# Paired gate/up weight loads in the expert stream, with a four-row feature layout

A Trainium2 kernel in raw Bass, reviewed for correctness before it was run.

## The reference

~~~python
import jax, jax.numpy as jnp
from jax import lax
import numpy as np
D_MODEL = 1024
BATCH = 1
SEQ = 256
DEPTH = 1
DEC_BATCH = 8
DEC_SEQ = 1
PAST_LEN = 2048
PAGE_SIZE = 128
N_META = 16
RET_HEADS = 4
RET_DK = 128
RET_DV = 256
RET_QK = RET_HEADS * RET_DK
RET_V = RET_HEADS * RET_DV
CHUNK = 128
LEAD_PAD = (-N_META) % CHUNK
ROPE_BASE = 10000.0
POOL_WINDOWS = (2, 4, 8, 16)
POOL_GROUPS = 4
POOL_GROUP_DIM = D_MODEL // 8
POOL_WIDTH = POOL_GROUPS * POOL_GROUP_DIM
POOL_BUF = max(POOL_WINDOWS) - 1
N_EXPERTS = 32
TOP_K = 4
D_FF = D_MODEL
SWIGLU_LIMIT = 7.0
SWIGLU_ALPHA = 1.702
MOE_BLOCK = 128
EPS = 1e-6
IN_WIDTHS = (RET_QK, RET_QK, RET_V, RET_V, POOL_WIDTH, D_MODEL, D_MODEL)
IN_TOTAL = sum(IN_WIDTHS)
IN_SPLITS = tuple(int(s) for s in np.cumsum(IN_WIDTHS)[:-1])
kernel_name = "gated_retention_pool_moe_step"
def rmsnorm(x, g):
    xf = x.astype(jnp.float32)
    y = xf * lax.rsqrt(jnp.mean(xf * xf, axis=-1, keepdims=True) + EPS)
    return (y * g.astype(jnp.float32)).astype(x.dtype)
def rotary(x, pos):
    d = x.shape[-1]
    inv = jnp.power(ROPE_BASE, -jnp.arange(0, d, 2, dtype=jnp.float32) / d)
    ang = pos[:, None] * inv[None, :]
    cos, sin = jnp.cos(ang), jnp.sin(ang)
    x1, x2 = x[..., : d // 2], x[..., d // 2:]
    return jnp.concatenate([x1 * cos - x2 * sin, x2 * cos + x1 * sin], axis=-1)
def retention(q, k, v, S0, chunk):
    B, H, T, dk = q.shape
    dv = v.shape[-1]
    nc = T // chunk
    log_g = jnp.log1p(-jnp.exp2(-5.0 - jnp.arange(H, dtype=jnp.float32)))
    i = jnp.arange(chunk, dtype=jnp.float32)
    diff = i[:, None] - i[None, :]
    mask = jnp.where(diff[None] >= 0, jnp.exp(jnp.maximum(diff, 0.0)[None] * log_g[:, None, None]), 0.0)
    q_dec = jnp.exp((i + 1.0)[None, :] * log_g[:, None])
    k_dec = jnp.exp((chunk - 1.0 - i)[None, :] * log_g[:, None])
    c_dec = jnp.exp(chunk * log_g)
    def to_chunks(a):
        return a.reshape(B, H, nc, chunk, a.shape[-1]).transpose(2, 0, 1, 3, 4)
    def step(S, xs):
        qc, kc, vc = xs
        scores = jnp.einsum('bhid,bhjd->bhij', qc, kc) * mask
        intra = jnp.einsum('bhij,bhjv->bhiv', scores, vc)
        cross = jnp.einsum('bhid,bhdv->bhiv', qc * q_dec[..., None], S)
        S_new = S * c_dec[:, None, None] + jnp.einsum('bhjd,bhjv->bhdv', kc * k_dec[..., None], vc)
        return S_new, intra + cross
    S_fin, o = lax.scan(step, S0, (to_chunks(q), to_chunks(k), to_chunks(v)))
    o = o.transpose(1, 2, 0, 3, 4).reshape(B, H, T, dv)
    return o, S_fin
def pool_mix(p, prev, pos0):
    B, T, W = p.shape
    ext = jnp.concatenate([prev.astype(p.dtype), p], axis=1)
    extf = ext.astype(jnp.float32)
    cs = jnp.concatenate([jnp.zeros((B, 1, W), jnp.float32), jnp.cumsum(extf, axis=1)], axis=1)
    pos = pos0 + jnp.arange(T, dtype=jnp.int32)
    outs = []
    for gi, w in enumerate(POOL_WINDOWS):
        sl = slice(gi * POOL_GROUP_DIM, (gi + 1) * POOL_GROUP_DIM)
        hi = cs[:, POOL_BUF + 1: POOL_BUF + 1 + T, sl]
        lo = cs[:, POOL_BUF + 1 - w: POOL_BUF + 1 - w + T, sl]
        cnt = jnp.minimum(pos + 1, w).astype(jnp.float32)
        outs.append((hi - lo) / cnt[None, :, None])
    pooled = jnp.concatenate(outs, axis=-1) - p.astype(jnp.float32)
    return pooled, ext[:, -POOL_BUF:]
def mixer(u, S0, pool_prev, pos0, lead_pad, chunk, w_in, ret_gn, pool_w, pool_scale,
          w_ret_branch, w_pool_branch, w_out):
    B, T, _ = u.shape
    proj = jnp.einsum('btd,de->bte', u, w_in)
    q, k, v, g, p, ga, gb = jnp.split(proj, IN_SPLITS, axis=-1)
    def heads(a, d):
        return a.reshape(B, T, RET_HEADS, d).transpose(0, 2, 1, 3).astype(jnp.float32)
    pos = (pos0 + jnp.arange(T, dtype=jnp.int32)).astype(jnp.float32)
    qh = rotary(heads(q, RET_DK), pos)
    kh = rotary(heads(k, RET_DK), pos) * (RET_DK ** -0.5)
    vh = heads(v, RET_DV)
    if lead_pad:
        padw = ((0, 0), (0, 0), (lead_pad, 0), (0, 0))
        qh, kh, vh = jnp.pad(qh, padw), jnp.pad(kh, padw), jnp.pad(vh, padw)
    o, S_new = retention(qh, kh, vh, S0.astype(jnp.float32), chunk)
    o = o[:, :, lead_pad:].transpose(0, 2, 1, 3)
    mu = jnp.mean(o, axis=-1, keepdims=True)
    var = jnp.mean(jnp.square(o - mu), axis=-1, keepdims=True)
    o = (o - mu) * lax.rsqrt(var + EPS) * ret_gn.astype(jnp.float32).reshape(RET_HEADS, RET_DV)
    o = o.reshape(B, T, RET_V).astype(u.dtype)
    ya = jnp.einsum('btc,cd->btd', jax.nn.silu(g) * o, w_ret_branch)
    pooled, pool_new = pool_mix(p, pool_prev, pos0)
    pooled = pooled.astype(u.dtype).reshape(B, T, POOL_GROUPS, POOL_GROUP_DIM)
    pooled = jnp.einsum('btgc,gce->btge', pooled, pool_w).reshape(B, T, POOL_WIDTH) * pool_scale
    yb = jnp.einsum('btc,cd->btd', pooled, w_pool_branch)
    merged = jax.nn.sigmoid(ga) * ya + jax.nn.sigmoid(gb) * yb
    return jnp.einsum('btd,de->bte', merged, w_out), S_new.astype(S0.dtype), pool_new
def moe(x, w_router, b_router, w_gate_up, b_gate_up, w_down, b_down):
    B, T, D = x.shape
    xt = x.reshape(B * T, D)
    NT = B * T
    NA = NT * TOP_K
    logits = jnp.einsum('td,de->te', xt, w_router).astype(jnp.float32) + b_router.astype(jnp.float32)
    top_val, top_idx = lax.top_k(logits, TOP_K)
    gates = jax.nn.softmax(top_val, axis=-1)
    flat_e = top_idx.reshape(-1)
    order = jnp.argsort(flat_e)
    sorted_e = flat_e[order]
    counts = jnp.bincount(flat_e, length=N_EXPERTS)
    padded = ((counts + MOE_BLOCK - 1) // MOE_BLOCK) * MOE_BLOCK
    pad_end = jnp.cumsum(padded)
    pad_start = pad_end - padded
    start = jnp.cumsum(counts) - counts
    dest = pad_start[sorted_e] + jnp.arange(NA, dtype=jnp.int32) - start[sorted_e]
    NB = (NA + MOE_BLOCK - 1) // MOE_BLOCK + N_EXPERTS
    row_tok = jnp.full((NB * MOE_BLOCK,), NT, jnp.int32).at[dest].set((order // TOP_K).astype(jnp.int32))
    block_e = jnp.minimum(jnp.searchsorted(pad_end, jnp.arange(NB, dtype=pad_end.dtype) * MOE_BLOCK, side='right'),
                          N_EXPERTS - 1)
    x_pad = jnp.concatenate([xt, jnp.zeros((1, D), xt.dtype)], axis=0)
    def expert_block(args):
        tok, e = args
        xb = x_pad[tok]
        h = jnp.einsum('rd,df->rf', xb, w_gate_up[e]) + b_gate_up[e]
        gate = jnp.minimum(h[:, :D_FF], SWIGLU_LIMIT)
        up = jnp.clip(h[:, D_FF:], -SWIGLU_LIMIT, SWIGLU_LIMIT)
        glu = gate * jax.nn.sigmoid(gate * SWIGLU_ALPHA)
        return jnp.einsum('rf,fd->rd', (up + 1.0) * glu, w_down[e]) + b_down[e]
    out_buf = lax.map(expert_block, (row_tok.reshape(NB, MOE_BLOCK), block_e)).reshape(NB * MOE_BLOCK, D)
    y_sorted = out_buf[dest]
    g_sorted = gates.reshape(-1)[order].astype(y_sorted.dtype)
    y = jnp.zeros((NT, D), y_sorted.dtype).at[order // TOP_K].add(y_sorted * g_sorted[:, None])
    return y.reshape(B, T, D).astype(x.dtype)
def setup_inputs(seed: int = 0) -> dict:
    key = jax.random.key(seed)
    ks = jax.random.split(key, 24)
    f32 = jnp.float32
    nrm = lambda k, shape, s: jax.random.normal(k, shape, f32) * s
    return {
        "x_prompt": nrm(ks[0], (BATCH, SEQ, D_MODEL), 1.0),
        "x_sample": nrm(ks[1], (DEC_BATCH, DEC_SEQ, D_MODEL), 1.0),
        "state_ret": nrm(ks[2], (DEPTH, DEC_BATCH, RET_HEADS, RET_DK, RET_DV), 0.5),
        "state_pool": nrm(ks[3], (DEPTH, DEC_BATCH, POOL_BUF, POOL_WIDTH), 1.0),
        "meta_tokens": nrm(ks[4], (N_META, D_MODEL), 1.0),
        "norm_mix": 1.0 + nrm(ks[5], (DEPTH, D_MODEL), 0.05),
        "w_in": nrm(ks[6], (DEPTH, D_MODEL, IN_TOTAL), D_MODEL ** -0.5),
        "ret_gn": 1.0 + nrm(ks[7], (DEPTH, RET_V), 0.05),
        "pool_w": nrm(ks[8], (DEPTH, POOL_GROUPS, POOL_GROUP_DIM, POOL_GROUP_DIM), POOL_GROUP_DIM ** -0.5),
        "pool_scale": 1.0 + nrm(ks[9], (DEPTH, POOL_WIDTH), 0.05),
        "w_ret_branch": nrm(ks[10], (DEPTH, RET_V, D_MODEL), RET_V ** -0.5),
        "w_pool_branch": nrm(ks[11], (DEPTH, POOL_WIDTH, D_MODEL), POOL_WIDTH ** -0.5),
        "w_out": nrm(ks[12], (DEPTH, D_MODEL, D_MODEL), D_MODEL ** -0.5),
        "norm_ffn": 1.0 + nrm(ks[13], (DEPTH, D_MODEL), 0.05),
        "w_router": nrm(ks[14], (DEPTH, D_MODEL, N_EXPERTS), D_MODEL ** -0.5),
        "b_router": nrm(ks[15], (DEPTH, N_EXPERTS), 0.01),
        "w_gate_up": nrm(ks[16], (DEPTH, N_EXPERTS, D_MODEL, 2 * D_FF), D_MODEL ** -0.5),
        "b_gate_up": nrm(ks[17], (DEPTH, N_EXPERTS, 2 * D_FF), 0.02),
        "w_down": nrm(ks[18], (DEPTH, N_EXPERTS, D_FF, D_MODEL), D_FF ** -0.5),
        "b_down": nrm(ks[19], (DEPTH, N_EXPERTS, D_MODEL), 0.02),
        "norm_final": 1.0 + nrm(ks[20], (D_MODEL,), 0.05),
    }
def reference(x_prompt, x_sample, state_ret, state_pool, meta_tokens, norm_mix, w_in, ret_gn, pool_w,
              pool_scale, w_ret_branch, w_pool_branch, w_out, norm_ffn, w_router, b_router, w_gate_up,
              b_gate_up, w_down, b_down, norm_final):
    B = x_prompt.shape[0]
    meta = jnp.broadcast_to(meta_tokens.astype(x_prompt.dtype)[None], (B, N_META, D_MODEL))
    hp = jnp.concatenate([meta, x_prompt], axis=1)
    hs = x_sample
    S0_p = jnp.zeros((B, RET_HEADS, RET_DK, RET_DV), state_ret.dtype)
    P0_p = jnp.zeros((B, POOL_BUF, POOL_WIDTH), x_prompt.dtype)
    rs_p, ps_p, rs_s, ps_s = [], [], [], []
    for l in range(DEPTH):
        mix_args = (w_in[l], ret_gn[l], pool_w[l], pool_scale[l], w_ret_branch[l], w_pool_branch[l], w_out[l])
        moe_args = (w_router[l], b_router[l], w_gate_up[l], b_gate_up[l], w_down[l], b_down[l])
        mp, Sp, Pp = mixer(rmsnorm(hp, norm_mix[l]), S0_p, P0_p, 0, LEAD_PAD, CHUNK, *mix_args)
        hp = hp + mp
        hp = hp + moe(rmsnorm(hp, norm_ffn[l]), *moe_args)
        ms, Ss, Ps = mixer(rmsnorm(hs, norm_mix[l]), state_ret[l], state_pool[l], PAST_LEN, 0, hs.shape[1],
                           *mix_args)
        hs = hs + ms
        hs = hs + moe(rmsnorm(hs, norm_ffn[l]), *moe_args)
        rs_p.append(Sp); ps_p.append(Pp); rs_s.append(Ss); ps_s.append(Ps)
    y_prompt = rmsnorm(hp[:, N_META:], norm_final)
    y_sample = rmsnorm(hs, norm_final)
    ret_state_prompt = jnp.stack(rs_p)
    pool_state_prompt = jnp.stack(ps_p)
    ret_state_sample = jnp.stack(rs_s)
    pool_state_sample = jnp.stack(ps_s)
    return (y_prompt, y_sample, ret_state_prompt, pool_state_prompt, ret_state_sample, pool_state_sample)
_drawn_inputs = setup_inputs
def setup_inputs(seed=0):
    import zlib
    import numpy as np
    out = dict(_drawn_inputs(seed))
    spreads = {}
    factors = {'b_gate_up': 5.648, 'b_down': 6.54}
    for name, (base, spread) in spreads.items():
        noise = np.random.default_rng([zlib.crc32(name.encode()), seed]).standard_normal(out[name].shape)
        drawn = base * np.exp(spread * noise) if base else spread * noise
        out[name] = __import__('jax').numpy.asarray(drawn.astype(out[name].dtype))
    for name, factor in factors.items():
        out[name] = (out[name] * factor).astype(out[name].dtype)
    return out
~~~

## The kernel before

This version passed the check below.

Parts that the change does not touch are left out, as marked.

~~~python
from contextlib import ExitStack
import numpy as np
import concourse.bass as bass
from concourse import mybir
F32 = mybir.dt.float32
F32R = mybir.dt.float32r
I32 = mybir.dt.int32
U32 = mybir.dt.uint32
ALU = mybir.AluOpType
ACT = mybir.ActivationFunctionType
AX = mybir.AxisListType
P = 128
D = 1024
KD = D // P
WARM = 6
NPR, NS, NM = 256, 8, 16
NT = NPR + NS
NA = NT + NM
H, DK, DV = 4, 128, 256
PG = 4
WINDOWS = (2, 4, 8, 16)
PBUF = 15
NE = 32
TOPK = 4
CAP = 64
NPASS = -(-NT // CAP)
NPAIR = NE // 2
ALPHA, LIMIT = 1.702, 7.0
EPS = 1e-6
PAST = 2048
FAR = 4096.0
UNIT = 2048
SLOT = 2 * UNIT
RING = 8
RING_EARLY = 6
KC = KD // 2
HEAD = [(0, "gu", k) for k in range(KC)] + [(1, "gu", k) for k in range(KC)]
DOWN = [(0, "dn", q) for q in range(KC)]
BODY = [(0, "gu", k) for k in range(KC)] + DOWN + [(1, "gu", k) for k in range(KC)]
LAST = HEAD + DOWN + [(1, "dn", q) for q in range(KC)]
PASS = len(HEAD) + (NPAIR - 2) * len(BODY) + len(LAST)
assert PASS % RING == 0 and 2 * len(BODY) % RING == 0 and NPAIR % 2 == 0
BIAS_AT = 9
ADDS = KD * (NPAIR - 1)
GATHERS = NPAIR + 1
V0, K0, Q0, P0, G0, GA0, GB0 = 0, 8, 12, 16, 20, 28, 36
PROJ = [*range(8, 16), *range(4, 8), *range(0, 4), *range(24, 28), *range(16, 24), *range(28, 36), *range(36, 44)]
N_IN = len(PROJ)
T_POOL, T_YB, T_YA, T_OUT, T_END = 44, 48, 56, 64, 72
AUX_BANKS = {}
AUX_AFTER = {n: [] for n in range(-1, T_END)}
def _aux(after, name, banks):
    AUX_BANKS[name] = banks
    AUX_AFTER[after].append(name)
# ... lines 55 to 73 left out
AUX = [a for n in range(-1, T_END) for a in AUX_AFTER[n]]
AUX_AT = {a: i for i, a in enumerate(AUX)}
# ... lines 76 to 81 left out
CHUNKS = ([("in", n) for n in range(0, N_IN, 2)] + [("pb", c) for c in range(2)]
          + [("ret", c) for c in range(4)] + [("out", c) for c in range(4)])
MIX_SLOTS = 4
C_PB = N_IN // 2
C_RET, C_OUT = C_PB + 2, C_PB + 6
# ... lines 87 to 89 left out
ROOT_AFTER = {21: 0, 23: 1, 34: 2}
CONST = {}
# ... lines 92 to 97 left out
N_CONST = _o + (-_o) % 4
EARLY = CONST["before"][0]
N_KEPT = CONST["cos"][0]
def constants():
# ... lines 102 to 129 left out
    put("fold", np.tile(np.eye(NE), (P // NE, 1)))
# ... lines 131 to 134 left out
CHUNK_DEC = [float(np.exp(np.float32(P) * g)) for g in log_decay()]
STEP_DEC = [float(np.exp(g)) for g in log_decay()]
def build(nc, ins, outs):
# ... lines 138 to 140 left out
    with ExitStack() as ctx:
        def sem(name):
            return ctx.enter_context(nc.semaphore(name))
        mixer_only = ExitStack()
        def sb(name, n, dt=F32, where=ctx):
            return where.enter_context(nc.sbuf_tensor(name, [P, n], dt))
        def msb(name, n):
            return sb(name, n, F32, mixer_only)
        ring = sb("ring", RING_EARLY * SLOT)
        def slot(s):
            if s < RING_EARLY:
                return ring[:, s * SLOT:(s + 1) * SLOT]
# ... lines 153 to 241 left out
        mixer_only.close()
        late_ring = sb("late_ring", (RING - RING_EARLY) * SLOT)
        x_T = sb("x_T", KD * P).rearrange("p (k j c) -> p k j c", k=KD, j=2)
        act_T = sb("act_T", 2 * KD * CAP).rearrange("p (j k c) -> p j k c", j=2, k=KD)
# ... lines 246 to 259 left out
        y_rows = y_squares
        act_last = out_sq.rearrange("p (j k c) -> p j k c", j=2, k=KD)
        psum = ctx.enter_context(nc.psum_tensor("psum", [P, 8, 512], F32))
        def banks(a, n=1):
            return psum[:, a:a + n].rearrange("p b c -> p (b c)")
        def y_tok(t):
            return banks((0, 2, 6)[t], 2)
        Y_HALVES = [(n, t) for n in range(2) for t in (0, 1, 2)]
        x_in = [sem(f"x_in{t}") for t in range(3)]
        ident_in, consts_in, rows_in, hist_in, misc_in, final_in = (
            sem(n) for n in ("ident_in", "consts_in", "rows_in", "hist_in", "misc_in", "final_in"))
        wmix_in = [sem(f"wmix_in{s}") for s in range(MIX_SLOTS)]
        state_in = [sem(f"state_in{s}") for s in range(4)]
        state_out = [sem(f"state_out{s}") for s in range(4)]
        expert_in = [sem(f"expert_in{s}") for s in range(RING)]
        stored, y_out = sem("stored"), sem("y_out")
        cleared, sq_done, rms_done, rstd_ready, rstd_turned = (
            sem(n) for n in ("cleared", "sq_done", "rms_done", "rstd_ready", "rstd_turned"))
        params_turned, params_ready, x_turned, u_ready, kept = (
            sem(n) for n in ("params_turned", "params_ready", "x_turned", "u_ready", "kept"))
        norm_in, norm_turned, norm_ready, few_turned, raw_scaled, few_scaled, first_half_in = (
            sem(n) for n in ("norm_in", "norm_turned", "norm_ready", "few_turned", "raw_scaled", "few_scaled",
                             "first_half_in"))
        tile_done, act_took, dve_took = sem("tile_done"), sem("act_took"), sem("dve_took")
        aux_done, aux_took, roped = sem("aux_done"), sem("aux_took"), sem("roped")
        pooled_ready, k_only_ready, k_meta_ready, few_cleared = (
            sem(n) for n in ("pooled_ready", "k_only_ready", "k_meta_ready", "few_cleared"))
        outer_read, o_s_ready, ret_out = sem("outer_read"), sem("o_s_ready"), sem("ret_out")
        spread_ready, spread_rooted = sem("spread_ready"), sem("spread_rooted")
        zeroed = sem("zeroed")
        y_squared, y_turned, xn_ready, router_ready, totals_done = (
            sem(n) for n in ("y_squared", "y_turned", "xn_ready", "router_ready", "totals_done"))
        squares_summed = sem("squares_summed")
        parts_done, parts_took = sem("parts_done"), sem("parts_took")
# ... lines 294 to 296 left out
        dve_step, act_step, pool_step = sem("dve_step"), sem("act_step"), sem("pool_step")
        used, half_done = sem("used"), sem("half_done")
        one_hot_ready, pair_hot_ready, gated_ready, gathered, x_ready = (
            sem(n) for n in ("one_hot_ready", "pair_hot_ready", "gated_ready", "gathered", "x_ready"))
# ... lines 301 to 311 left out
        y_whole, y_kept, y_returned, y_restored = (sem(n) for n in ("y_whole", "y_kept", "y_returned", "y_restored"))
        ffn_in, b_gu_in, gates_ready = (sem(n) for n in ("ffn_in", "b_gu_in", "gates_ready"))
        y_full, y_sq, y_summed, y_weighted, y_rms, y_rstd, y_ready, y_s_ready = (
            sem(n) for n in ("y_full", "y_sq", "y_summed", "y_weighted", "y_rms", "y_rstd", "y_ready", "y_s_ready"))
        class Steps:
            def __init__(self, eng, s):
                self.eng, self.s, self.n, self.base = eng, s, 0, 0
            def __call__(self, ins):
                self.n += 1
                ins.then_inc(self.s, 1)
                return ins
            def wait(self):
                self.eng.wait_ge(self.s, self.n + self.base)
        def wait_taken(eng, n):
            if n < T_YB:
                eng.wait_ge(act_took, n + 1)
            else:
                eng.wait_ge(dve_took, n - T_YB + 1)
        TILES = ((0, P), (P, P), (2 * P, NS))
        gu_w = ins["w_gate_up"].rearrange("l e (k p i) f -> (l e) p k (i f)", p=P, i=2)
        dn_w = ins["w_down"].rearrange("l e (k p i) f -> (l e) p k (i f)", p=P, i=4)
        def chunk_slot(chunks, c, b=0):
            return (c if chunks is HEAD else len(HEAD) + b * len(BODY) + c) % RING
        def chunk_number(r, chunks, p, c):
            if chunks is HEAD:
                return PASS * r + c
            return PASS * r + len(BODY) * (p - 1) + len(HEAD) + c
        def chunk_there(r, chunks, p, c, b=0):
            before = c if chunks is HEAD else len(HEAD) + b * len(BODY) + c
            whole = 16 * (PASS // RING) * r + 16 * (before // RING + 1)
            if chunks is HEAD:
                return whole
            return whole + 16 * len(BODY) // RING * (p - b - 1)
        def load_chunk(sp, chunks, p, c, b=0):
            j, part, k = chunks[c]
            s = chunk_slot(chunks, c, b)
            if part == "gu":
                e = 2 * (0 if chunks is HEAD else p) + j
                src = gu_w[bass.ds(e, 1), :, k, :].rearrange("a p f -> p (a f)")
                sp.dma_start(slot(s), src).then_inc(expert_in[s], 16)
                return
            e, h = 2 * (p - 1 + j) + k % 2, k // 2
            if chunks is not LAST:
                src = dn_w[bass.ds(e, 1), :, h, :].rearrange("a p f -> p (a f)")
                sp.dma_start(slot(s), src).then_inc(expert_in[s], 16)
                return
            final = c == len(LAST) - 1
            for i, n in [(i, 1) for i in range(4)] if final else ((0, 2), (2, 2)):
                for x in range(2):
                    to = chunk_slot(chunks, c - 1 + x, b)
                    src = dn_w[bass.ds(e - 1 + x, 1), :, h, i * D:(i + n) * D].rearrange("a p f -> p (a f)")
                    sp.dma_start(slot(to)[:, i * D:(i + n) * D], src).then_inc(
                        expert_in[to] if i == 0 else last_in[i - 1] if final else later_in[2 * j + h], 16)
        block = ctx.enter_context(nc.Block())
        @block.sync
        def _(sp):
            w_in = ins["w_in"].rearrange("l (k p) n -> p (l k) n", p=P)
            w_pb = ins["w_pool_branch"].rearrange("l (k p) n -> p (l k) n", p=P)
            w_ret = ins["w_ret_branch"].rearrange("l (k p) n -> p (l k) n", p=P)
            w_out = ins["w_out"].rearrange("l (k p) n -> p (l k) n", p=P)
            for t in range(2):
                sp.dma_start(tok[:, t, :], x_prompt[0, t * P:(t + 1) * P, :]).then_inc(x_in[t], 16)
# ... lines 374 to 376 left out
            def mix_chunk(i):
# ... lines 378 to 382 left out
                if kind == "in":
# ... lines 384 to 386 left out
                    if i == 0:
                        sp.dma_start(dst[:, 0:KD // 2], src[:, 0:KD // 2]).then_inc(first_half_in, 16)
                        dst, src = dst[:, KD // 2:], src[:, KD // 2:]
                elif kind == "pb":
                    src = w_pb[:, :, c * 512:c * 512 + 512]
                    dst = dst.rearrange("p (k n) -> p k n", k=PG)
                else:
                    src = (w_ret if kind == "ret" else w_out)[:, :, c * 256:c * 256 + 256]
                    dst = dst.rearrange("p (k n) -> p k n", k=KD)
                sp.dma_start(dst, src).then_inc(wmix_in[s], 16)
            for i in range(C_PB):
                mix_chunk(i)
                if i == MIX_SLOTS - 1:
                    sp.dma_start(mix_consts[:, :], ins["consts"][:, N_KEPT:]).then_inc(consts_in, 16)
                    sp.dma_start(consts[:, EARLY:], ins["consts"][:, EARLY:N_KEPT]).then_inc(consts_in, 16)
                if i == MIX_SLOTS + 3:
                    sp.wait_ge(u_ready, KD)
                if i in (MIX_SLOTS + 3, MIX_SLOTS + 5):
                    load_chunk(sp, HEAD, None, (i - MIX_SLOTS - 3) // 2)
            sp.wait_ge(o_s_ready, 1)
            for s in range(4):
                sp.wait_ge(state_out[s], 32)
            sp.wait_ge(stored, 16 * 3)
            for s in range(2, 4):
                load_chunk(sp, HEAD, None, s)
            for i in range(C_PB, len(CHUNKS)):
                mix_chunk(i)
            sp.wait_ge(dve_took, T_OUT - T_YB)
            for s in range(RING_EARLY, RING):
                load_chunk(sp, HEAD, None, s)
            for s in range(2):
                sp.wait_ge(tile_done, last_tile(len(CHUNKS) - MIX_SLOTS + 2 * s + 1) + 1)
                load_chunk(sp, HEAD, None, 4 + s)
            def stream(r, chunks, p, b=0):
                for c in range(len(chunks)):
                    if chunks is LAST and chunks[c][1] == "dn" and chunks[c][2] % 2 == 0:
                        continue
                    sp.wait_ge(used, chunk_number(r, chunks, p, c) - RING + 1)
                    load_chunk(sp, chunks, p, c, b)
            with sp.Fori(1, NPAIR - 1, 2) as p:
                for b in range(2):
                    stream(0, BODY, p + b, b)
            sp.wait_ge(passes_ready, 1)
            passes = sp.value_load(passes_i[0:1, 0:1], min_val=1, max_val=NPASS)
            stream(0, LAST, NPAIR - 1)
            with sp.If(passes > 1):
                with sp.Fori(1, NPASS) as r:
                    with sp.If(passes > r):
                        stream(r, HEAD, None)
                        with sp.Fori(1, NPAIR - 1, 2) as p:
                            for b in range(2):
                                stream(r, BODY, p + b, b)
                        stream(r, LAST, NPAIR - 1)
            sp.wait_ge(y_first_ready, 1)
            sp.dma_start(y_prompt[0, 0:P, :], normed[:, 0, :]).then_inc(y_out, 16)
            sp.wait_ge(y_s_ready, 1)
            sp.dma_start(y_sample.rearrange("b s d -> (b s) d"), normed[0:NS, 2, :]).then_inc(y_out, 16)
            sp.wait_ge(y_out, 16 * 3)
            sp.wait_ge(stored, 16 * 3)
# ... lines 446 to 449 left out
        def _(pool):
            step = Steps(pool, pool_step)
            nc.gpsimd.memset(small[:, 0:4], 1.0).then_inc(cleared, 1)
            nc.gpsimd.memset(y_sums, 0.0).then_inc(zeroed, 1)
            nc.gpsimd.memset(tok[:, 2, :], 0.0).then_inc(cleared, 1)
            nc.gpsimd.memset(place[:, :, :], FAR).then_inc(zeroed, 1)
            nc.gpsimd.memset(k_few[:, :], 0.0).then_inc(few_cleared, 1)
            nc.gpsimd.memset(q_only[:, :, :, :], 0.0).then_inc(few_cleared, 1)
            pool.wait_ge(wmix_in[0], 16)
            bg = ins["b_gate_up"].rearrange("l e (m p) -> (l e m) p", p=4 * P)
            pool.dma_start(rows[:, P:5 * P], bg).then_inc(b_gu_in, 16)
            pool.dma_start(hist[0:NS * PBUF, :], state_pool.rearrange("l b t c -> (l b t) c")).then_inc(hist_in, 16)
            pool.wait_ge(wmix_in[MIX_SLOTS - 1], 16)
            for b in range(4):
                pool.dma_start(state_s[:, b], state_ret[0, b].rearrange("h d v -> d h v")).then_inc(state_in[b], 16)
            pool.dma_start(pool_w, ins["pool_w"].rearrange("l g c e -> c (l g) e")).then_inc(misc_in, 16)
            pool.dma_start(w_router, ins["w_router"].rearrange("l (k p) e -> p (l k) e", p=P)).then_inc(misc_in, 16)
            pool.dma_start(b_router[:, :], ins["b_router"].broadcast_to([P, NE])).then_inc(misc_in, 16)
            pool.dma_start(ffn_pairs.rearrange("p (k i) -> p k i", i=2),
                           ins["norm_ffn"].rearrange("l (k p i) -> p (l k) i", p=P, i=2)).then_inc(ffn_in, 16)
            pool.dma_start(pool_sample[0, :, 0:PBUF - 1, :], state_pool[0, :, 1:PBUF, :]).then_inc(stored, 16)
            def only_k(b):
                if b >= 2:
                    pool.wait_ge(aux_done, AUX_AT[("outer", b - 2)] + 1)
                nc.gpsimd.tensor_scalar(k_only[:, b % 2], k_few, const("of_row")[:, b:b + 1], None,
                                        ALU.mult).then_inc(k_only_ready, 1)
            pool.wait_ge(consts_in, 32)
            pool.wait_ge(aux_took, AUX_AT[("k", 3)] + 1)
            nc.gpsimd.tensor_scalar(k_meta, k_few, const("meta_dec"), None, ALU.mult).then_inc(k_meta_ready, 1)
            only_k(0)
            only_k(1)
            n = NM + NPR
            for g, w in enumerate(WINDOWS):
                pool.wait_ge(act_took, P0 + g + 1)
                src, lag = p_ext[:, g], 1
                for i in range(g + 1):
                    dst = win[:, i % 2]
                    step(nc.gpsimd.tensor_tensor(dst[:, 2 * lag - 1:n], src[:, 2 * lag - 1:n],
                                                 src[:, lag - 1:n - lag], ALU.add))
                    step.wait()
                    src, lag = dst, 2 * lag
                step(nc.gpsimd.tensor_scalar(src[:, NM:n], src[:, NM:n], 1.0 / w, None, ALU.mult))
                pool.wait_ge(aux_took, AUX_AT[("hist",)] + 1)
                step(nc.gpsimd.tensor_tensor(hist_sum[:, g], hist_sum[:, g], p_s[:, g], ALU.add))
                step.wait()
                step(nc.gpsimd.tensor_scalar(hist_sum[:, g], hist_sum[:, g], 1.0 / w, None, ALU.mult))
                step(nc.gpsimd.tensor_tensor(pooled[:, g, 0:NPR], src[:, NM:n], p_ext[:, g, NM:n], ALU.subtract))
                step.wait()
                nc.gpsimd.tensor_tensor(pooled[:, g, NPR:NT], hist_sum[:, g], p_s[:, g],
# ... lines 499 to 522 left out
            pool.wait_ge(aux_done, AUX_AT[("z_s",)] + 1)
            nc.gpsimd.memset(normed[:, 2, :], 0.0).then_inc(zeroed, 1)
            pool.wait_ge(chosen_ready, 1)
            pool.wait_ge(xn_ready, 3)
            pool.dma_start(b_dn[0:NE, :], ins["b_down"].rearrange("l e d -> (l e) d")).then_inc(bias_in, 16)
            pool.dma_start(w_final[:, :], ins["norm_final"].rearrange("(a d) -> a d", a=1).broadcast_to([P, D])).then_inc(
                final_in, 16)
        @block.tensor
        def _(pe):
            mm = pe.matmul
            def aux(a):
# ... lines 534 to 577 left out
                elif kind == "o":
                    c = a[1]
                    before = ("s_meta",) if c == 0 else ("s_next", 0)
                    pe.wait_ge(aux_took, max(AUX_AT[("score", c)], AUX_AT[before]) + 1)
                    for h in range(H):
                        o = banks(bank, 2)[:, h * DV:(h + 1) * DV]
# ... lines 584 to 732 left out
            for t, (c0, n) in enumerate(TILES):
                for d in range(KD):
                    last = pe.transpose(banks((4, 6, 0)[t], 2)[0:n, d * P:(d + 1) * P], y_T[:, d, c0:c0 + n], ident)
                last.then_inc(y_turned, 1)
            def keep_busy(bank, n):
# ... lines 738 to 740 left out
            pe.wait_ge(chosen_ready, 1)
            before = const("before")
            mm(psum[:, 2, 0:3 * NE], before, chosen.rearrange("p t e -> p (t e)"), start=True, stop=False)
            mm(psum[:, 2, NE:3 * NE].rearrange("p (t e) -> p t e", t=2), ones, chosen[:, 0:1].broadcast_to([P, 2, NE]),
               start=False, stop=False)
            mm(psum[:, 2, 2 * NE:3 * NE], ones, chosen[:, 1], start=False, stop=True).then_inc(placed, 1)
            keep_busy(3, 1)
            def count_tokens():
                for t in range(3):
                    last = mm(psum[:, 3, 0:NE], ones, chosen[:, t], start=t == 0, stop=t == 2)
                last.then_inc(totals_done, 1)
            def use_gate_up(r, chunks, p, c, j, half, b=0):
                k = chunks[c][2]
                e = 2 * p + j
                s = chunk_slot(chunks, c, b)
                if half == 0:
                    if k % 2 == 0:
                        if chunks is HEAD and j == 1:
                            pe.wait_ge(x_second_ready, 2 * r + 1 + k // 2)
                        else:
                            pe.wait_ge(x_ready, 2 * GATHERS * r + e + 1 + j + k // 2)
                    pe.wait_ge(expert_in[s], chunk_there(r, chunks, p, c, b))
                order = [(i, n) for n in range(2) for i in range(2)] if k == KC - 1 else [(i, n) for i in range(2)
                                                                                          for n in range(2)]
                for i, n in order[2 * half:2 * half + 2]:
                    x = x_T[:, 2 * k + i, 1 - j]
                    gate, up = (slot(s)[:, i * UNIT + a + n * 512:i * UNIT + a + (n + 1) * 512] for a in (0, D))
                    first, final = k == 0 and i == 0, k == KC - 1 and i == 1
                    mm(psum[0:CAP, 2 * j + n], x, gate, start=first, stop=final)
                    last = mm(psum[CAP:P, 2 * j + n], x, up, start=first, stop=final)
                    if final and n == 0:
                        last.then_inc(half_done, 1)
                if half == 1:
                    last.then_inc(used, 1)
            def down_rows(slots, hidden, h, i, n):
                for j in range(2):
                    w = slot(slots[j])[:, i * D + n * 512:i * D + (n + 1) * 512]
                    last = mm(psum[j * CAP:(j + 1) * CAP, 4 + n], hidden[:, j, 4 * h + i], w, start=h == 0 and i == 0,
                              stop=h == 1 and i == 3)
                if h == 1 and i == 3 and n == 0:
                    last.then_inc(down_half, 1)
                return last
            def down_there(r, chunks, p, c, b=0):
                slots = [chunk_slot(chunks, c + j, b) for j in range(2)]
                for j in range(2):
                    pe.wait_ge(expert_in[slots[j]], chunk_there(r, chunks, p, c + j, b))
                return slots
            def use_down(r, chunks, p, c, b=0):
                slots = down_there(r, chunks, p, c, b)
                h = chunks[c][2] // 2
                order = [(i, n) for n in range(2) for i in range(4)] if h else [(i, n) for i in range(4)
                                                                              for n in range(2)]
                for i, n in order:
                    last = down_rows(slots, act_T, h, i, n)
                last.then_inc(used, 2)
            def use_last_down(r, c, hidden, piece):
                p = NPAIR - 1
# ... lines 798 to 801 left out
                else:
                    slots = [chunk_slot(LAST, c + x) for x in range(2)]
                    if 2 * j + h < 3:
                        pe.wait_ge(later_in[2 * j + h], 32 * r + 32)
                if j == 1 and h == 0 and piece == 0:
                    for n in range(2):
                        pe.wait_ge(out_split, 2 * NPAIR * r + 2 * p + n)
                        for i in range(2):
                            last = down_rows(slots, hidden, h, i, n)
                else:
                    for i in (2 * piece, 2 * piece + 1):
                        if j == 1 and h == 1 and i > 0:
                            pe.wait_ge(last_in[i - 1], 32 * r + 32)
                        for n in range(2):
                            last = down_rows(slots, hidden, h, i, n)
                if piece == 1:
                    last.then_inc(used, 2)
            def hold_clock(r):
                pe.wait_ge(zeros_ready, r + 1)
                mm(psum[:, 0], one_hot[:, 0].rearrange("p j c -> p (j c)"), consts[:, 0:512], start=False, stop=False)
            def turn_hidden(r, p, j):
                for m in range(KD):
                    if m % 4 == 0:
                        pe.wait_ge(raw_ready, 2 * NE * r + 4 * p + 2 * j + 1 + m // 4)
                    f0 = m // 4 * 4 * P + m % 4
                    last = pe.transpose(psum[:, 6 + m // 4, (m % 4) * P:(m % 4 + 1) * P],
                                        h_raw[:, j, f0:f0 - m % 4 + 4 * P:4], ident)
                last.then_inc(hidden_turned, 1)
            def gather(r, g, half, bank, part=None):
                blocks = range(4 * half, 4 * half + 4) if part is None else range(4 * half + 2 * part, 4 * half + 2 * part + 2)
                if half == 0 and part != 1:
                    pe.wait_ge(one_hot_ready, GATHERS * r + g + 1)
                for k in blocks:
                    d0 = k // 2 * 2 * P + k % 2
                    for t in range(3):
                        last = mm(psum[:, bank + half, (k % 4) * P:(k % 4 + 1) * P],
                                  normed[:, t, d0:d0 - k % 2 + 2 * P:2],
                                  one_hot[:, t].rearrange("p j c -> p (j c)"), start=t == 0, stop=t == 2)
                if part != 0:
                    last.then_inc(gathered, 1)
            def turn_gates(r):
                pe.wait_ge(gates_ready, r + 1)
                for t, (c0, n) in enumerate(TILES):
                    last = pe.transpose(psum[0:NE, 3, c0:c0 + n], gates[0:n, t], ident[0:n, 0:n])
                last.then_inc(gates_turned, 1)
            def turn_gated(r, p, bank):
                pe.wait_ge(gated_ready, NPAIR * r + p + 1)
                for t in range(3):
                    last = pe.transpose(psum[:, bank, t * P:(t + 1) * P], gated[:, t].rearrange("p j c -> p (j c)"), ident)
                last.then_inc(gated_turned, 1)
            def scatter(r, s, tiles, bias=False):
                for d in tiles:
# ... lines 854 to 882 left out
            def one_pass(r, known=None):
                if known is None:
                    pe.wait_ge(xn_ready, 3)
                gather(r, 0, 0, 4)
                if known is None:
# ... lines 888 to 1005 left out
        def _(act_e):
            step = Steps(act_e, act_step)
            A = nc.scalar.activation
            act_e.dma_start(consts[:, 0:EARLY], ins["consts"][:, 0:EARLY]).then_inc(ident_in, 16)
            for o, name, n in ((0, "norm_mix", 8), (8, "ret_gn", 8), (16, "pool_scale", 4), (20, "norm_ffn", 8)):
                act_e.dma_start(rows[o:o + n, 0:P], ins[name].rearrange("l (a p) -> (l a) p", p=P)).then_inc(
                    rows_in if o else norm_in, 16)
            act_e.wait_ge(cleared, 1)
            step(A(small[:, 1:2], small[:, 0:1], ACT.Sqrt))
            act_e.wait_ge(norm_ready, 1)
            for k in range(KD):
                act_e.wait_ge(x_turned, k // 2 * 2 + 2)
                A(x_raw[:, k, 0:NPR], psum[:, 4 + k // 2, (k % 2) * NPR:(k % 2 + 1) * NPR], ACT.Copy,
                  scale=norm_mix[:, k:k + 1]).then_inc(raw_scaled, 1)
            act_e.wait_ge(ident_in, 16)
            act_e.wait_ge(sq_done, 1)
            A(rms, sumsq[:, 0:3], ACT.Sqrt, bias=const("eps")[:, 0:1]).then_inc(rms_done, 1)
            for n in range(T_YB):
# ... lines 1024 to 1052 left out
                else:
                    g = n - T_POOL
                    last = A(pooled[:, g], ps[:, 0:NT], ACT.Copy, scale=pool_scale[:, g:g + 1])
                last.then_inc(act_took, 1)
                if n in ROOT_AFTER:
                    i = ROOT_AFTER[n]
                    heads = 1 if i == 2 else H
                    act_e.wait_ge(spread_ready, i + 1)
                    A(spread[:, 0:heads], moments[:, 0:heads, 1], ACT.Sqrt, bias=const("eps")[:, 0:1]).then_inc(
                        spread_rooted, 1)
            A(small[:, 1:2], small[:, 0:1], ACT.Sqrt)
            act_e.wait_ge(parts_done, 1)
            nc.scalar.copy(logit_parts[:, :], psum[:, 7, 0:NT]).then_inc(parts_took, 1)
            act_e.wait_ge(squares_summed, 1)
            A(rms, psum[:, 3, 3 * NE:3 * NE + 3], ACT.Sqrt, bias=const("eps")[:, 0:1], scale=1.0 / D).then_inc(rms_done, 1)
            act_e.wait_ge(zeroed, 6)
            act_e.wait_ge(rstd_ready, 2)
            for t, (_, n) in enumerate(TILES):
                act_e.wait_ge(y_turned, t + 1)
                A(normed[0:n, t], banks((4, 6, 0)[t], 2)[0:n], ACT.Copy, scale=rstd[0:n, t:t + 1]).then_inc(xn_ready, 1)
            def exponents():
                act_e.wait_ge(neg_ready, 1)
                for t, (_, n) in enumerate(TILES):
                    A(expd[0:n, t], logits[0:n, t], ACT.Exp, bias=neg_top[0:n, t:t + 1]).then_inc(exp_ready, 1)
                A(sumsq[0:1, 0:1], sumsq[0:1, 0:1], ACT.Silu).then_inc(out_split, 1)
            def take_hidden(r, p, j, last):
                act_e.wait_ge(half_done, NE * r + 2 * p + j + 1)
                nc.scalar.copy(h_raw[:, j, 0:512], psum[:, 2 * j]).then_inc(raw_ready, 1)
                act_e.wait_ge(used, last + 1)
                nc.scalar.copy(h_raw[:, j, 512:D], psum[:, 2 * j + 1]).then_inc(raw_ready, 1)
            def silu(r, p, j):
                act_e.wait_ge(gate_clipped, NE * r + 2 * p + j + 1)
                A(hs[:, :, :], hg[:, :, :], ACT.Silu, scale=ALPHA).then_inc(silu_ready, 1)
            def take_gates(r, p, bank, gate):
                act_e.wait_ge(gated_turned, NPAIR * r + p + 1)
                A(g_T[:, :], psum[:, bank, 0:NT], ACT.Copy, accum_out=gate).then_inc(g_T_ready, 1)
            def take_down(r, p, last, gate):
                act_e.wait_ge(down_half, NPAIR * r + p + 1)
                act_e.wait_ge(g_T_ready, NPAIR * r + p + 1)
                A(out_hi[:, 0:512], psum[:, 4], ACT.Copy, scale=gate).then_inc(out_ready, 1)
                act_e.wait_ge(used, last + 1)
                A(out_hi[:, 512:D], psum[:, 5], ACT.Copy, scale=gate).then_inc(out_ready, 1)
            def load_passes():
                act_e.wait_ge(passes_ready, 1)
                return act_e.value_load(passes_i[0:1, 0:1], min_val=1, max_val=NPASS)
            def one_pass(r, known=None):
                if known is None:
                    exponents()
                act_e.wait_ge(gates_turned, r + 1)
                nc.scalar.copy(g_b[0:NE, :], psum[0:NE, 3, 0:NT]).then_inc(g_b_ready, 1)
                take_hidden(r, 0, 0, chunk_number(r, HEAD, 0, KC - 1))
                silu(r, 0, 0)
                take_hidden(r, 0, 1, chunk_number(r, HEAD, 0, 2 * KC - 1))
# ... lines 1106 to 1126 left out
            def finish(passes):
# ... lines 1128 to 1133 left out
                act_e.wait_ge(y_summed, 1)
                A(rms, y_sum, ACT.Sqrt, bias=const("eps")[:, 0:1], scale=1.0 / D).then_inc(y_rms, 1)
                act_e.wait_ge(y_weighted, 6)
                act_e.wait_ge(y_rstd, 1)
                A(normed[:, 1], normed[:, 1], ACT.Copy, scale=rstd[:, 1:2]).then_inc(y_ready, 1)
                act_e.wait_ge(y_ready, 1)
                act_e.dma_start(y_prompt[0, P:2 * P, :], normed[:, 1, :]).then_inc(y_out, 16)
            passes = one_pass(0)
            with act_e.If(passes < 2):
# ... lines 1143 to 1153 left out
        def _(dve):
            V = nc.vector
# ... lines 1156 to 1261 left out
            dve.wait_ge(rms_done, 1)
            V.reciprocal(rstd, rms).then_inc(rstd_ready, 1)
            dve.wait_ge(params_turned, 1)
            V.tensor_copy(params[:, 8:28], psum[:, 3, 384 + 8:384 + 28]).then_inc(params_ready, 1)
# ... lines 1266 to 1327 left out
            dve.wait_ge(rms_done, 2)
            V.reciprocal(rstd, rms).then_inc(rstd_ready, 1)
            dve.wait_ge(rstd_ready, 2)
            dve.wait_ge(logits_done, 1)
# ... lines 1332 to 1393 left out
            last.then_inc(neg_ready, 1)
            dve.wait_ge(ffn_in, 16)
            take_first_x(0, 0)
            dve.wait_ge(totals_done, 1)
# ... lines 1398 to 1463 left out
            def one_pass(r, known=None):
# ... lines 1465 to 1471 left out
                def bodies(first, end, added):
                    with dve.Fori(first, end) as p:
# ... lines 1474 to 1478 left out
                        take_x(r, p + 1, 2)
                        dve.wait_ge(used, chunk_number(r, BODY, p, 2 * KC - 1) + 1)
                        after_silu(r, p, 0, act_T)
                        take_hot(r, p - 1, hot_T)
# ... lines 1483 to 1504 left out
            def finish(passes):
                dve.wait_ge(final_in, 16)
                for i, (n, t) in enumerate(Y_HALVES):
# ... lines 1508 to 1510 left out
                    if i == 5:
                        V.tensor_tensor(y_sum, y_sums[:, 0:3], y_sums[:, 3:6], ALU.add).then_inc(y_summed, 1)
                    V.tensor_tensor(normed[0:rows_n, t, c], y_tok(t)[0:rows_n, c], w_final[0:rows_n, c], ALU.mult).then_inc(
                        y_weighted, 1)
                dve.wait_ge(y_rms, 1)
                V.reciprocal(rstd, rms).then_inc(y_rstd, 1)
                dve.wait_ge(y_weighted, 6)
                dve.wait_ge(y_rstd, 1)
                V.tensor_scalar(normed[:, 0], normed[:, 0], rstd[:, 0:1], None, ALU.mult).then_inc(y_first_ready, 1)
                V.tensor_scalar(normed[0:NS, 2], normed[0:NS, 2], rstd[0:NS, 2:3], None, ALU.mult).then_inc(y_s_ready, 1)
            passes = one_pass(0)
            with dve.If(passes < 2):
# ... lines 1523 to 1539 left out
_INS = ["x_prompt", "x_sample", "state_ret", "state_pool", "meta_tokens", "norm_mix", "w_in", "ret_gn", "pool_w",
        "pool_scale", "w_ret_branch", "w_pool_branch", "w_out", "norm_ffn", "w_router", "b_router", "w_gate_up",
        "b_gate_up", "w_down", "b_down", "norm_final"]
_OUTS = [(1, NPR, D), (NS, 1, D), (1, 1, H, DK, DV), (1, 1, PBUF, PG * P), (1, NS, H, DK, DV), (1, NS, PBUF, PG * P)]
def kernel(**inputs):
# ... lines 1545 to 1550 left out
    ins = {n[3:]: nc.dram_tensor(n, a.shape, F32, kind="ExternalInput").ap() for n, a in arrays.items()}
    outs = [nc.dram_tensor(f"out_{i}", s, F32, kind="ExternalOutput").ap() for i, s in enumerate(_OUTS)]
# ... lines 1553 to 1556 left out
~~~

## The change

The gate/up weights are regrouped so that each partition holds four consecutive rows, and one DMA fills two neighbouring ring slots with a longer contiguous run. The normalised activations are stored already permuted to that order, so the gather reads contiguous columns, and the FFN norm weights follow the same order. The first body keeps single-slot loads so that they can start as soon as each head slot is free. New semaphores (`pair_in`, `first_rows_in`) count the paired and the early loads, and the per-slot counts of `expert_in` are reworked to match.

~~~diff
--- before.py
+++ after.py
@@ -271,8 +271,10 @@
         wmix_in = [sem(f"wmix_in{s}") for s in range(MIX_SLOTS)]
         state_in = [sem(f"state_in{s}") for s in range(4)]
         state_out = [sem(f"state_out{s}") for s in range(4)]
         expert_in = [sem(f"expert_in{s}") for s in range(RING)]
+        pair_in = [sem(f"pair_in{q}") for q in range(RING // 2)]
+        first_rows_in = sem("first_rows_in")
         stored, y_out = sem("stored"), sem("y_out")
         cleared, sq_done, rms_done, rstd_ready, rstd_turned = (
             sem(n) for n in ("cleared", "sq_done", "rms_done", "rstd_ready", "rstd_turned"))
         params_turned, params_ready, x_turned, u_ready, kept = (
@@ -327,29 +329,41 @@
                 eng.wait_ge(act_took, n + 1)
             else:
                 eng.wait_ge(dve_took, n - T_YB + 1)
         TILES = ((0, P), (P, P), (2 * P, NS))
-        gu_w = ins["w_gate_up"].rearrange("l e (k p i) f -> (l e) p k (i f)", p=P, i=2)
+        gu_w = ins["w_gate_up"].rearrange("l e (k p i) f -> (l e) p k (i f)", p=P, i=4)
         dn_w = ins["w_down"].rearrange("l e (k p i) f -> (l e) p k (i f)", p=P, i=4)
         def chunk_slot(chunks, c, b=0):
             return (c if chunks is HEAD else len(HEAD) + b * len(BODY) + c) % RING
         def chunk_number(r, chunks, p, c):
             if chunks is HEAD:
                 return PASS * r + c
             return PASS * r + len(BODY) * (p - 1) + len(HEAD) + c
+        TWO_BODIES = (NPAIR - 2) // 2
         def chunk_there(r, chunks, p, c, b=0):
-            before = c if chunks is HEAD else len(HEAD) + b * len(BODY) + c
-            whole = 16 * (PASS // RING) * r + 16 * (before // RING + 1)
+            before = 16 * (1 + TWO_BODIES + 2) * r
             if chunks is HEAD:
-                return whole
-            return whole + 16 * len(BODY) // RING * (p - b - 1)
+                return before + 16
+            if chunks is LAST:
+                return before + 16 * (1 + TWO_BODIES + 1 + c // RING)
+            return before + 32 + 8 * (p - b - 1)
+        def pair_there(r, p, c, b):
+            return 16 * 2 * TWO_BODIES * r + 16 * (1 + BODY[c][0]) + 16 * (p - b - 1)
+        def slots_of_pair(s):
+            return ring[:, s * SLOT:(s + 2) * SLOT] if s < RING_EARLY else late_ring[:, (s - RING_EARLY) * SLOT:(s - RING_EARLY + 2) * SLOT]
+        def gate_up_rows(e, k):
+            return gu_w[bass.ds(e, 1), :, k // 2, k % 2 * SLOT:(k % 2 + 1) * SLOT].rearrange("a p f -> p (a f)")
+        def load_pair(sp, p, c, b):
+            j, _, k = BODY[c]
+            s = chunk_slot(BODY, c, b)
+            src = gu_w[bass.ds(2 * p + j, 1), :, k // 2, :].rearrange("a p f -> p (a f)")
+            sp.dma_start(slots_of_pair(s), src).then_inc(pair_in[s // 2], 16)
         def load_chunk(sp, chunks, p, c, b=0):
             j, part, k = chunks[c]
             s = chunk_slot(chunks, c, b)
             if part == "gu":
                 e = 2 * (0 if chunks is HEAD else p) + j
-                src = gu_w[bass.ds(e, 1), :, k, :].rearrange("a p f -> p (a f)")
-                sp.dma_start(slot(s), src).then_inc(expert_in[s], 16)
+                sp.dma_start(slot(s), gate_up_rows(e, k)).then_inc(expert_in[s], 16)
                 return
             e, h = 2 * (p - 1 + j) + k % 2, k // 2
             if chunks is not LAST:
                 src = dn_w[bass.ds(e, 1), :, h, :].rearrange("a p f -> p (a f)")
@@ -420,11 +434,27 @@
             def stream(r, chunks, p, b=0):
                 for c in range(len(chunks)):
                     if chunks is LAST and chunks[c][1] == "dn" and chunks[c][2] % 2 == 0:
                         continue
+                    if chunks is BODY and chunks[c][1] == "gu":
+                        if chunks[c][2] % 2 == 0:
+                            sp.wait_ge(used, chunk_number(r, chunks, p, c + 1) - RING + 1)
+                            load_pair(sp, p, c, b)
+                        continue
                     sp.wait_ge(used, chunk_number(r, chunks, p, c) - RING + 1)
                     load_chunk(sp, chunks, p, c, b)
-            with sp.Fori(1, NPAIR - 1, 2) as p:
+            def stream_first_body():
+                for c in range(len(BODY)):
+                    sp.wait_ge(used, chunk_number(0, BODY, 1, c) - RING + 1)
+                    j, part, k = BODY[c]
+                    if part == "dn":
+                        load_chunk(sp, BODY, 1, c)
+                    else:
+                        s = chunk_slot(BODY, c)
+                        sp.dma_start(slot(s), gate_up_rows(2 + j, k)).then_inc(pair_in[s // 2] if k % 2 else first_rows_in, 16)
+            stream_first_body()
+            stream(0, BODY, 2, 1)
+            with sp.Fori(3, NPAIR - 1, 2) as p:
                 for b in range(2):
                     stream(0, BODY, p + b, b)
             sp.wait_ge(passes_ready, 1)
             passes = sp.value_load(passes_i[0:1, 0:1], min_val=1, max_val=NPASS)
@@ -464,10 +494,10 @@
                 pool.dma_start(state_s[:, b], state_ret[0, b].rearrange("h d v -> d h v")).then_inc(state_in[b], 16)
             pool.dma_start(pool_w, ins["pool_w"].rearrange("l g c e -> c (l g) e")).then_inc(misc_in, 16)
             pool.dma_start(w_router, ins["w_router"].rearrange("l (k p) e -> p (l k) e", p=P)).then_inc(misc_in, 16)
             pool.dma_start(b_router[:, :], ins["b_router"].broadcast_to([P, NE])).then_inc(misc_in, 16)
-            pool.dma_start(ffn_pairs.rearrange("p (k i) -> p k i", i=2),
-                           ins["norm_ffn"].rearrange("l (k p i) -> p (l k) i", p=P, i=2)).then_inc(ffn_in, 16)
+            pool.dma_start(ffn_pairs.rearrange("p (k i) -> p k i", i=4),
+                           ins["norm_ffn"].rearrange("l (k p i) -> p (l k) i", p=P, i=4)).then_inc(ffn_in, 16)
             pool.dma_start(pool_sample[0, :, 0:PBUF - 1, :], state_pool[0, :, 1:PBUF, :]).then_inc(stored, 16)
             def only_k(b):
                 if b >= 2:
                     pool.wait_ge(aux_done, AUX_AT[("outer", b - 2)] + 1)
@@ -758,9 +788,16 @@
                         if chunks is HEAD and j == 1:
                             pe.wait_ge(x_second_ready, 2 * r + 1 + k // 2)
                         else:
                             pe.wait_ge(x_ready, 2 * GATHERS * r + e + 1 + j + k // 2)
-                    pe.wait_ge(expert_in[s], chunk_there(r, chunks, p, c, b))
+                    if chunks is not BODY:
+                        pe.wait_ge(expert_in[s], chunk_there(r, chunks, p, c, b))
+                    elif b == 0:
+                        pe.wait_ge(first_rows_in, 16 * (KC // 2 * j + k // 2 + 1))
+                        if k % 2 == 1:
+                            pe.wait_ge(pair_in[s // 2], pair_there(r, p, c, b))
+                    elif k % 2 == 0:
+                        pe.wait_ge(pair_in[s // 2], pair_there(r, p, c, b))
                 order = [(i, n) for n in range(2) for i in range(2)] if k == KC - 1 else [(i, n) for i in range(2)
                                                                                           for n in range(2)]
                 for i, n in order[2 * half:2 * half + 2]:
                     x = x_T[:, 2 * k + i, 1 - j]
@@ -831,12 +868,11 @@
                 blocks = range(4 * half, 4 * half + 4) if part is None else range(4 * half + 2 * part, 4 * half + 2 * part + 2)
                 if half == 0 and part != 1:
                     pe.wait_ge(one_hot_ready, GATHERS * r + g + 1)
                 for k in blocks:
-                    d0 = k // 2 * 2 * P + k % 2
                     for t in range(3):
                         last = mm(psum[:, bank + half, (k % 4) * P:(k % 4 + 1) * P],
-                                  normed[:, t, d0:d0 - k % 2 + 2 * P:2],
+                                  normed[:, t, k * P:(k + 1) * P],
                                   one_hot[:, t].rearrange("p j c -> p (j c)"), start=t == 0, stop=t == 2)
                 if part != 0:
                     last.then_inc(gathered, 1)
             def turn_gates(r):
@@ -1068,9 +1104,11 @@
             act_e.wait_ge(zeroed, 6)
             act_e.wait_ge(rstd_ready, 2)
             for t, (_, n) in enumerate(TILES):
                 act_e.wait_ge(y_turned, t + 1)
-                A(normed[0:n, t], banks((4, 6, 0)[t], 2)[0:n], ACT.Copy, scale=rstd[0:n, t:t + 1]).then_inc(xn_ready, 1)
+                A(normed[0:n, t].rearrange("p (k i c) -> p k i c", k=2, i=4),
+                  banks((4, 6, 0)[t], 2)[0:n].rearrange("p (k c i) -> p k i c", k=2, i=4), ACT.Copy,
+                  scale=rstd[0:n, t:t + 1]).then_inc(xn_ready, 1)
             def exponents():
                 act_e.wait_ge(neg_ready, 1)
                 for t, (_, n) in enumerate(TILES):
                     A(expd[0:n, t], logits[0:n, t], ACT.Exp, bias=neg_top[0:n, t:t + 1]).then_inc(exp_ready, 1)
~~~

## The check

The check is the build for the chip, then a run in the instruction-level simulator with its race detector on. The run must end, and the outputs must be finite and agree with the reference within bounds. The ways it can end:

A. it passes
B. a data race: two accesses to the same memory (SBUF, PSUM or DRAM) that nothing orders, a PSUM bank conflict among them
C. a semaphore race: a wait that different increments can meet, or an increment or clear that is not ordered with a wait and can change what the wait sees
D. deadlock or hang: instructions wait on each other for ever, whether the build finds the cycle, the simulator stops, or the run times out
E. NaN or inf turns up in an output or on the way
F. wrong values: finite, but they differ from the reference by more than the check allows
G. a read of memory that was never written or still holds another tile's data, or an access out of bounds
H. the build refuses the kernel: no space, an operand or instruction that the hardware rules do not allow, or a check of the builder such as low-precision accumulation
I. the chip stops the program with an error

## The review, before the run

**Layout, safe.** `gate_up_rows(e, k)` gives row (k//2)·512 + 4p + 2(k%2) + i. `x_T` block kk = 2k+i therefore needs feature (kk//4)·512 + 4p + kk%4. The new ACT copy writes position k·512 + i·128 + c from source k·512 + 4c + i, and `gather` reads `k * P:(k + 1) * P`. `ffn_pairs` with `i=4` has the same order. The strided PSUM read has three free dimensions and equal shapes on both sides.

**Slots, safe.** `len(HEAD)` = 8 and `len(BODY)` = 12. Gate/up pairs start at slots 0 and 2 for b=0, and at 4 and 6 for b=1. They are always even and never straddle `RING_EARLY` = 6. `load_pair` waits for chunk c+1−8, so both slots are free and there is no cycle.

**`expert_in` counts, safe.** Each slot gets 1 head load, 7 down loads and 2 last loads per pass, which is 10. The formulas give 16, then 32 + 8(p−b−1), then 144 and 160.

**`pair_in` counts, safe.** Each semaphore gets two increments per two bodies. `pair_there` gives 16 and 32 in body 1, then 48 and 64 in body 3. The second load on a given `pair_in` is issued only after PE has used the first.

**`first_rows_in`, not safe.** Four SP DMAs share this one semaphore: body-1 chunks c = 0, 2, 8 and 10. PE waits for 16, 32, 48 and 64 in turn.
- SP issues c=0 once `used` ≥ 1 and c=2 once `used` ≥ 3. Both conditions come from head chunks, before PE reaches body 1.
- When PE executes `pe.wait_ge(first_rows_in, 16 * (KC // 2 * j + k // 2 + 1))` for 16, both +16 increments can be outstanding. Nothing waits between the two loads.
- The increment of c=2 alone, or part of each, can meet the wait for c=0. The wait for 32 has the same trouble: c=8 is issued at `used` ≥ 9, while c=2 may still be pending.
- The Trainium skill's page on DMA bandwidth and descriptors says that completion is not FIFO per issuing engine, and asks for one semaphore per in-flight slot.
- The rest of the kernel keeps that rule, with `x_in[t]`, `state_in[b]`, `expert_in[s]` and a separate `first_half_in`. Where DMAs do share a semaphore, the visible waits are for the total, such as `consts_in` 32.

**Later odd bodies, not safe either.** For b=0, only `k % 2 == 1` waits on `pair_in`.
- The streaming loops use b=0 for every odd p, so p = 3, 5, … also take this branch.
- There `first_rows_in` already stands at 64, so the waits at k=0 and k=2 pass at once.
- The rows of k=0 now come from `load_pair`, which signals only `pair_in`. PE can read slot 0 or 2 while that DMA is still writing it.
- `x_ready` and `used` give no edge from the DMA to the read. This is an unordered SBUF access. It would be the first failure if the checker took DMAs of one queue as completing in order.

**Which comes first.** The ambiguous `first_rows_in` wait occurs in body 1. The missing `pair_in` wait first matters in body 3, two bodies later. A checker that treats DMA completions as unordered therefore stops on the semaphore.

**Other places.** Five more semaphores should fit. The source of `load_pair` and its destination are both [128, 8192] fp32. No numeric change is expected beyond the order of accumulation over features.

**Least trust:** the `elif b == 0` branch in `use_gate_up`, and above all its cumulative waits on `first_rows_in`.

Chances: A 3%, B 40%, C 48%, D 2%, E 1%, F 3%, G 1%, H 2%, I 0%.

Forecast: C.

## The result

The version failed with a semaphore race.

~~~text
SemaphoreRace: PE (I-1979) waits for semaphore $133 first_rows_in >= 16, which can be met by SP (I-139) (incremented it to 16) and also by SP (I-143) (incremented it to 32): on hardware the wait may pass after either.
~~~

## The repair

A later version passed the same check. Against the failing version:

~~~diff
--- before.py
+++ after.py
@@ -267,19 +267,19 @@
         Y_HALVES = [(n, t) for n in range(2) for t in (0, 1, 2)]
         x_in = [sem(f"x_in{t}") for t in range(3)]
         ident_in, consts_in, rows_in, hist_in, misc_in, final_in = (
             sem(n) for n in ("ident_in", "consts_in", "rows_in", "hist_in", "misc_in", "final_in"))
         wmix_in = [sem(f"wmix_in{s}") for s in range(MIX_SLOTS)]
         state_in = [sem(f"state_in{s}") for s in range(4)]
         state_out = [sem(f"state_out{s}") for s in range(4)]
         expert_in = [sem(f"expert_in{s}") for s in range(RING)]
         pair_in = [sem(f"pair_in{q}") for q in range(RING // 2)]
-        first_rows_in = sem("first_rows_in")
+        second_half_in = [sem(f"second_half_in{i}") for i in range(4)]
         stored, y_out = sem("stored"), sem("y_out")
         cleared, sq_done, rms_done, rstd_ready, rstd_turned = (
             sem(n) for n in ("cleared", "sq_done", "rms_done", "rstd_ready", "rstd_turned"))
         params_turned, params_ready, x_turned, u_ready, kept = (
             sem(n) for n in ("params_turned", "params_ready", "x_turned", "u_ready", "kept"))
         norm_in, norm_turned, norm_ready, few_turned, raw_scaled, few_scaled, first_half_in = (
             sem(n) for n in ("norm_in", "norm_turned", "norm_ready", "few_turned", "raw_scaled", "few_scaled",
                              "first_half_in"))
         tile_done, act_took, dve_took = sem("tile_done"), sem("act_took"), sem("dve_took")
@@ -444,19 +444,20 @@
                     load_chunk(sp, chunks, p, c, b)
             def stream_first_body():
                 for c in range(len(BODY)):
                     sp.wait_ge(used, chunk_number(0, BODY, 1, c) - RING + 1)
                     j, part, k = BODY[c]
                     if part == "dn":
                         load_chunk(sp, BODY, 1, c)
                     else:
                         s = chunk_slot(BODY, c)
-                        sp.dma_start(slot(s), gate_up_rows(2 + j, k)).then_inc(pair_in[s // 2] if k % 2 else first_rows_in, 16)
+                        sp.dma_start(slot(s), gate_up_rows(2 + j, k)).then_inc(
+                            second_half_in[KC // 2 * j + k // 2] if k % 2 else pair_in[s // 2], 16)
             stream_first_body()
             stream(0, BODY, 2, 1)
             with sp.Fori(3, NPAIR - 1, 2) as p:
                 for b in range(2):
                     stream(0, BODY, p + b, b)
             sp.wait_ge(passes_ready, 1)
             passes = sp.value_load(passes_i[0:1, 0:1], min_val=1, max_val=NPASS)
             stream(0, LAST, NPAIR - 1)
             with sp.If(passes > 1):
@@ -785,24 +786,22 @@
                 s = chunk_slot(chunks, c, b)
                 if half == 0:
                     if k % 2 == 0:
                         if chunks is HEAD and j == 1:
                             pe.wait_ge(x_second_ready, 2 * r + 1 + k // 2)
                         else:
                             pe.wait_ge(x_ready, 2 * GATHERS * r + e + 1 + j + k // 2)
                     if chunks is not BODY:
                         pe.wait_ge(expert_in[s], chunk_there(r, chunks, p, c, b))
-                    elif b == 0:
-                        pe.wait_ge(first_rows_in, 16 * (KC // 2 * j + k // 2 + 1))
-                        if k % 2 == 1:
-                            pe.wait_ge(pair_in[s // 2], pair_there(r, p, c, b))
                     elif k % 2 == 0:
                         pe.wait_ge(pair_in[s // 2], pair_there(r, p, c, b))
+                    elif b == 0:
+                        pe.wait_ge(second_half_in[KC // 2 * j + k // 2], 16)
                 order = [(i, n) for n in range(2) for i in range(2)] if k == KC - 1 else [(i, n) for i in range(2)
                                                                                           for n in range(2)]
                 for i, n in order[2 * half:2 * half + 2]:
                     x = x_T[:, 2 * k + i, 1 - j]
                     gate, up = (slot(s)[:, i * UNIT + a + n * 512:i * UNIT + a + (n + 1) * 512] for a in (0, D))
                     first, final = k == 0 and i == 0, k == KC - 1 and i == 1
                     mm(psum[0:CAP, 2 * j + n], x, gate, start=first, stop=final)
                     last = mm(psum[CAP:P, 2 * j + n], x, up, start=first, stop=final)
                     if final and n == 0:
~~~

## Why

**The fault.** Four DMAs of the first body count on one semaphore. In `stream_first_body` every gate/up load with even k takes the second arm of `.then_inc(pair_in[s // 2] if k % 2 else first_rows_in, 16)`. These are body chunks c = 0, 2, 8 and 10. PE tells them apart only by value: `pe.wait_ge(first_rows_in, 16 * (KC // 2 * j + k // 2 + 1))`.

**Order of events.** SP waits for `chunk_number(0, BODY, 1, c) - RING + 1`, which is 8 + c − 8 + 1 = c + 1. So c=0 is issued at `used` ≥ 1 and c=2 at `used` ≥ 3. Both values come from the eight head chunks, each of which adds 1 to `used`.

No SP wait between the two loads asks whether c=0 has landed. When PE reaches body 1 and waits for 16, both loads can be in flight.

The increment of c=0 is meant to meet the wait, but the increment of c=2 can meet it too. That is the message: `first_rows_in >= 16` "can be met by SP (I-139) (incremented it to 16) and also by SP (I-143) (incremented it to 32)".

The second of these cannot be c=8. That load needs `used` ≥ 9, and the head supplies only 8, so it is issued after PE has passed this wait.

The wait for 32 has the same weakness. Once c=0 is used, c=8 may be issued while c=2 is still landing. The tool stopped before reporting that.

**A second fault in the same branch, not reported.** The `elif b == 0` arm also serves p = 3, 5, …, and body 1 of later passes. `first_rows_in` then already stands at 64, so its waits pass at once. There the rows of even k arrive by `load_pair`, which signals only `pair_in[s // 2]`. PE waits on that only at odd k, after it has read the even slot. By the code this is an unordered read. The check stopped earlier, so what it would have said is not shown (not run).

**The repair.** In the first body the two roles are swapped. The even-k load now signals `pair_in[s // 2]`, and each odd-k load signals its own `second_half_in[KC // 2 * j + k // 2]`.
- Chunks 0 and 2 have slots 0 and 2, so they count on `pair_in[0]` and `pair_in[1]`. The two loads named in the message no longer share a semaphore.
- `pair_in[0]` is raised again by c=8, which waits for `used` ≥ 9, after PE has passed its wait for 16 and used chunk 0.
- Each `second_half_in` semaphore gets one increment and is waited for at 16, so no other increment can meet the wait.

On PE, `elif k % 2 == 0` now waits on `pair_in` for both values of b. That covers both slots of a paired load before the first is read, which removes the second fault. In later odd bodies the `second_half_in` waits pass at once, harmlessly, because the pair wait already covers both slots.

This is a cure, not a silencing: in the first body each gate/up wait again names one load. Every changed line takes part. The layout change, the paired load and the `expert_in` arithmetic are untouched and passed with it.

Splitting `first_rows_in` into four semaphores without the swap would remove the reported race but leave the second fault (not run).

## On a chip

It can do harm on a chip. The Trainium skill's page "DMA: Bandwidth & Descriptors" says that a semaphore shared by two DMAs in flight can reach its count before the earlier one has fully landed, and it reports stale data read that way on trn2. Here PE could multiply by stale words in slot 0, though c=0 is issued well ahead and no run shown measures how often that would happen.

## The review in hindsight

The review named the cause and the right letter. The deciding step was to turn the SP waits into `used` ≥ 1 and `used` ≥ 3, to see that the head alone meets both, and so to find two loads of one semaphore in flight at PE's wait for 16.

It also found the missing `pair_in` wait of the later odd bodies. It ranked the two by order of execution, body 1 before body 3, and the message bears that out.

One sentence is loose: "Nothing waits between the two loads." SP does wait on `used` between them, as the review's own numbers show. What is missing is any wait for the first load to complete. The conclusion does not depend on the slip.

## What to carry to other kernels

When several DMAs count up on one semaphore and the consumer waits for partial counts, check whether a later load can be issued before the consumer has passed the wait for the earlier one. Issue order on one queue does not settle it; check that each load in flight has its own semaphore, or that the later load waits for a use that itself waited for the earlier load. When a first trip is loaded differently from the rest but shares the consumer's code, walk that code again for a later trip: a semaphore raised only in the first trip guards none of the later trips' loads.
